# A change to a kernel

A Trainium2 kernel in Tile. Each change is traced through the code before it is run; then its result is given, and at the end why.

## The inputs

From the reference program:

~~~python
D_MODEL = 1024
BATCH = 1
SEQ = 1024
DEPTH = 1
DEC_BATCH = 8
DEC_SEQ = 1
PAST_LEN = 8192
PAGE_SIZE = 128
D_MIX = 2 * D_MODEL
HGRN_HEADS = 8
HGRN_DK = 128
HGRN_DV = 128
D_HGRN = HGRN_HEADS * HGRN_DV
HGRN_CHUNK = 64
SSM_HEADS = 16
SSM_HEAD_DIM = 64
D_SSM = SSM_HEADS * SSM_HEAD_DIM
SSM_STATE = 128
SSM_GROUPS = 2
SSM_CONV = 4
SSM_CHUNK = 128
CONV_DIM = D_SSM + 2 * SSM_GROUPS * SSM_STATE
DT_MIN = 0.001
DT_MAX = 0.1
D_FF = 2816
FFN_CONV = 3
EPS = 1e-6
IN_SIZES = (HGRN_HEADS * HGRN_DK, HGRN_HEADS * HGRN_DK, D_HGRN, D_HGRN, D_SSM, CONV_DIM, SSM_HEADS)
D_IN = sum(IN_SIZES)
kernel_name = 'hymba_hgrn2_mamba2_convffn_step'
~~~

The reference program's inputs, by name, type and shape:

~~~text
x_prompt: float32 [1, 1024, 1024]
x_sample: float32 [8, 1, 1024]
state_hgrn: float32 [1, 8, 8, 128, 128]
state_ssm: float32 [1, 8, 16, 64, 128]
state_conv_ssm: float32 [1, 8, 3, 1536]
state_conv_ffn: float32 [1, 8, 2, 2816]
norm1_w: float32 [1, 1024]
w_in: float32 [1, 1024, 6672]
hgrn_lb: float32 [2, 1024]
hgrn_norm_w: float32 [1, 128]
ssm_conv_w: float32 [1, 4, 1536]
ssm_conv_b: float32 [1, 1536]
ssm_dt_bias: float32 [1, 16]
ssm_a_log: float32 [1, 16]
ssm_d: float32 [1, 16]
ssm_norm_w: float32 [1, 1024]
w_out: float32 [1, 2048, 1024]
norm2_w: float32 [1, 1024]
w_up: float32 [1, 1024, 5632]
ffn_conv_w: float32 [1, 3, 2816]
ffn_conv_b: float32 [1, 2816]
w_down: float32 [1, 2816, 1024]
final_norm_w: float32 [1024]
~~~

## The kernel

This version passes the check below.

~~~python
from contextlib import ExitStack
import concourse.bass as bass
import concourse.tile as tile
from concourse import mybir
from concourse._compat import with_exitstack
from concourse.masks import make_identity
F32 = mybir.dt.float32
F32R = mybir.dt.float32r
U8 = mybir.dt.uint8
AF = mybir.ActivationFunctionType
ALU = mybir.AluOpType
PSUM = bass.MemoryType.PSUM
DRAM = bass.MemoryType.DRAM
P = 128
DM = 1024
T = 1024
ND = 8
NT = T + ND
CH = 344
NCH = 3
KT = DM // P
H = 8
SH = 16
CHUNK = 128
NC = T // CHUNK
DFF = 2816
FT = DFF // P
XT = 12
EPS = 1e-6
UW = 1060
RND = 4
NBANK = {"mx": 4, "nx": 1}
HW = NT // 2
QW = HW // 2
TAGS = {"hT": (NT, 16), "big": (1056, 10), "e": (UW, 2), "z": (384, 4), "g": (NT, 1), "s": (HW, 13),
        "d": (HW, 4), "ld": (512, 2)}
OFF_Q, OFF_F, OFF_I, OFF_G = 0, 1024, 2048, 3072
OFF_Z, OFF_X, OFF_DT = 4096, 5120, 6656
@with_exitstack
def hybrid_layer(
    ctx: ExitStack, tc: tile.TileContext,
    x_prompt, x_sample, state_hgrn, state_ssm, state_conv_ssm, state_conv_ffn,
    norm1_w, w_in, hgrn_lb, hgrn_norm_w, ssm_conv_w, ssm_conv_b, ssm_dt_bias,
    ssm_a_log, ssm_d, ssm_norm_w, w_out, norm2_w, w_up, ffn_conv_w, ffn_conv_b,
    w_down, final_norm_w,
    y_prompt, y_sample, hgrn_prompt, hgrn_sample, ssm_prompt, ssm_sample,
    cs_prompt, cs_sample, cf_prompt, cf_sample,
):
    nc = tc.nc
    V, A, G, PE, SP = nc.vector, nc.scalar, nc.gpsimd, nc.tensor, nc.sync
    const = ctx.enter_context(tc.tile_pool(name="const", bufs=1))
    wpool = ctx.enter_context(tc.tile_pool(name="wpool", bufs=2))
    small = ctx.enter_context(tc.tile_pool(name="small", bufs=2))
    psmm = ctx.enter_context(tc.tile_pool(name="psmm", bufs=3, space=PSUM))
    psmx = ctx.enter_context(tc.tile_pool(name="psmx", bufs=5, space=PSUM))
    dram = ctx.enter_context(tc.tile_pool(name="dscr", bufs=1, space=DRAM))
    cnt = [0]
    def nm(s):
        cnt[0] += 1
        return f"{s}_{cnt[0]}"
    work = ctx.enter_context(tc.tile_pool(name="work", bufs=1))
    def tl(tag, name, dt=F32):
        w, n = TAGS[tag]
        return work.tile([P, w], dt, tag=tag, bufs=n, name=nm(name))
    def half(name):
        return tl("s", name)[:, :512]
    def bank(s, tag="mx"):
        return psmx.tile([P, 512], F32, tag=tag, bufs=NBANK[tag], name=nm(s))
    def mm(out, lhsT, rhs, start=True, stop=True):
        PE.matmul(out, lhsT, rhs, start=start, stop=stop)
    xT_d = dram.tile([KT, P, NT], F32, name="xT_d")
    hT_hi = [tl("hT", "hh", F32R) for _ in range(KT)]
    hT_lo = [tl("hT", "hl", F32R) for _ in range(KT)]
    xtm = []
    def load_x(i):
        n = P if i < 8 else ND
        xt = tl("big", "xt")[:, :DM]
        SP.dma_start(xt[:n], x_prompt[0, i * P:(i + 1) * P, :] if i < 8 else x_sample[:, 0, :])
        xtm.append((xt, i * P, n))
    def first_norm(tiles):
        xs = []
        for i in tiles:
            xt, t0, n = xtm[i]
            xn = [half("xn"), half("xn")]
            ss = small.tile([P, 4], F32, tag="ss", bufs=4, name=nm("ss"))
            for i in range(2):
                A.activation(xn[i][:n], xt[:n, i * 512:(i + 1) * 512], AF.Square, accum_out=ss[:n, i:i + 1])
            V.tensor_tensor(ss[:n, 2:3], ss[:n, 0:1], ss[:n, 1:2], op=ALU.add)
            A.activation(ss[:n, 3:4], ss[:n, 2:3], AF.Sqrt, bias=epsc[:n], scale=1.0 / DM)
            V.reciprocal(ss[:n, 3:4], ss[:n, 3:4])
            for i in range(2):
                V.tensor_scalar(xn[i][:n], xt[:n, i * 512:(i + 1) * 512], ss[:n, 3:4], None, op0=ALU.mult)
            xs.append((xn, t0, n))
        c0, c1 = xs[0][1], xs[-1][1] + xs[-1][2]
        for k in range(KT):
            tp = bank("tp")
            for xn, t0, n in xs:
                PE.transpose(tp[:, t0 - c0:t0 - c0 + n], xn[k // 4][:n, (k % 4) * P:(k % 4 + 1) * P], ident[:n, :n])
            A.activation(hT_hi[k][:, c0:c1], tp[:, :c1 - c0], AF.Copy, scale=col("n1", k))
            V.scalar_tensor_tensor(hT_lo[k][:, c0:c1], tp[:, :c1 - c0], col("n1", k),
                                   hT_hi[k][:, c0:c1].bitcast(F32), op0=ALU.mult, op1=ALU.subtract)
    def residual(tiles):
        c0 = xtm[tiles[0]][1]
        c1 = xtm[tiles[-1]][1] + xtm[tiles[-1]][2]
        for k in range(KT):
            tp = bank("xtp")
            for i in tiles:
                xt, t0, n = xtm[i]
                PE.transpose(tp[:, t0 - c0:t0 - c0 + n], xt[:n, k * P:(k + 1) * P], ident[:n, :n])
            xr = tl("z", "xr")[:, :c1 - c0]
            V.tensor_copy(xr, tp[:, :c1 - c0])
            SP.dma_start(xT_d[k, :, c0:c1], xr)
    ident = const.tile([P, P], F32, name="ident")
    make_identity(nc, ident)
    ones = const.tile([P, P], F32, name="ones")
    G.memset(ones, 1.0)
    tri = const.tile([P, P], F32, name="tri")
    G.affine_select(tri, ones, pattern=[[1, P]], compare_op=ALU.is_ge, fill=0.0, base=0, channel_multiplier=-1)
    epsc = const.tile([P, 1], F32, name="epsc")
    G.memset(epsc, EPS)
    def block_lower(dst, src, b):
        G.affine_select(
            dst.rearrange("p (c t) -> p c t", t=b), src.rearrange("p (c t) -> p c t", t=b),
            pattern=[[b, P // b], [0, b]], compare_op=ALU.is_gt, fill=0.0, base=0, channel_multiplier=-1)
    mge8 = const.tile([P, P], F32, name="mge8")
    block_lower(mge8, ones, 8)
    lowf = tl("e", "lowf")[:, :4 * P].rearrange("p (a t) -> p a t", t=P)
    block_lower(lowf[:, 1, :], ones, 1)
    block_lower(lowf[:, 2, :], ones, 2)
    block_lower(lowf[:, 3, :], ones, 4)
    mlev = const.tile([P, 3, P], U8, name="mlev")
    for i in range(3):
        nxt = lowf[:, i + 2, :] if i < 2 else mge8
        V.tensor_tensor(mlev[:, i, :], lowf[:, i + 1, :], nxt, op=ALU.subtract)
    vrows = tl("e", "vrows")[:, :2 * P].rearrange("p (a t) -> p a t", t=P)
    G.memset(vrows, 0.0)
    vlay = {}
    def vec(name, ap2d, half, row):
        n = ap2d.shape[0]
        G.dma_start(vrows[row:row + n, half, :], ap2d)
        vlay[name] = half * P + row
        return row + n
    for i in range(3):
        load_x(i)
    r = vec("n1", norm1_w[0].rearrange("(a b) -> a b", b=P), 0, 0)
    r = vec("lb", hgrn_lb.rearrange("r (a b) -> (r a) b", b=P), 0, r)
    r = vec("cw", ssm_conv_w[0].rearrange("r (a b) -> (r a) b", b=P), 0, r)
    r = vec("cb", ssm_conv_b[0].rearrange("(a b) -> a b", b=P), 0, r)
    r = vec("hn", hgrn_norm_w, 0, r)
    r = vec("sn", ssm_norm_w[0].rearrange("(a b) -> a b", b=P), 0, r)
    r = vec("n2", norm2_w[0].rearrange("(a b) -> a b", b=P), 0, r)
    r = vec("fw", ffn_conv_w[0].rearrange("r (a b) -> (r a) b", b=P), 1, 0)
    r = vec("fb", ffn_conv_b[0].rearrange("(a b) -> a b", b=P), 1, r)
    vps = bank("vps")
    for i in range(2):
        PE.transpose(vps[:, i * P:(i + 1) * P], vrows[:, i, :], ident)
    vcol = const.tile([P, 2 * P], F32, name="vcol")
    V.tensor_copy(vcol, vps[:, :2 * P])
    def col(name, i=0):
        c = vlay[name] + i
        return vcol[:, c:c + 1]
    for i in range(3, 9):
        load_x(i)
    for tiles in ((0, 1, 2), (3, 4, 5), (6, 7, 8)):
        first_norm(tiles)
        residual(tiles)
    def wload(src, kt, m=P):
        ws = wpool.tile([P, KT * P], F32, tag="ws", bufs=2, name=nm("ws"))
        wh = wpool.tile([P, KT * P], F32R, tag="wh", bufs=2, name=nm("wh"))
        wl = wpool.tile([P, KT * P], F32R, tag="wl", bufs=2, name=nm("wl"))
        n = kt * m
        SP.dma_start(ws[:, :n].rearrange("p (k m) -> p k m", m=m), src.rearrange("(k p) m -> p k m", p=P))
        A.copy(wh[:, :n], ws[:, :n])
        V.tensor_tensor(wl[:, :n], ws[:, :n], wh[:, :n].bitcast(F32), op=ALU.subtract)
        return (wh[:, :n].rearrange("p (k m) -> p k m", m=m), wl[:, :n].rearrange("p (k m) -> p k m", m=m))
    def prod(w, m0, m1, hi, lo, cs, s="mm"):
        ps = psmm.tile([P, 512], F32, tag="mm", name=nm(s))
        out = ps[:m1 - m0, :cs.stop - cs.start]
        kt = len(hi)
        for k in range(kt):
            mm(out, w[0][:, k, m0:m1], hi[k][:, cs], start=(k == 0), stop=False)
            mm(out, w[0][:, k, m0:m1], lo[k][:, cs], start=False, stop=False)
            mm(out, w[1][:, k, m0:m1], hi[k][:, cs], start=False, stop=(k == kt - 1))
        return out
    chunks = [slice(c * CH, (c + 1) * CH) for c in range(NCH)]
    def in_tile(off):
        w = wload(w_in[0, :, off:off + P], KT)
        for c, cs in enumerate(chunks):
            yield c, cs, prod(w, 0, P, hT_hi, hT_lo, cs)
    def conv_state(src2d, nrow, ntile, name):
        out = const.tile([P, ntile, nrow], F32, name=name)
        for j0 in range(0, ntile, 4):
            nj = min(4, ntile - j0)
            rt = half("rt")
            SP.dma_start(rt[:nrow, :nj * P], src2d[:, j0 * P:(j0 + nj) * P])
            ps = bank("cst", "nx")
            for j in range(nj):
                PE.transpose(ps[:, j * nrow:(j + 1) * nrow], rt[:nrow, j * P:(j + 1) * P], ident[:nrow, :nrow])
            V.tensor_copy(out[:, j0:j0 + nj, :], ps[:, :nj * nrow].rearrange("p (j r) -> p j r", r=nrow))
        return out
    bufT = conv_state(state_conv_ssm[0].rearrange("b r d -> (b r) d"), 24, XT, "bufT")
    Xg = [[None] * 4 for _ in range(2)]
    BT, CT, S = [None, None], [None, None], [None, None]
    last11 = const.tile([P, XT, 11], F32, name="last11")
    mix_d = dram.tile([16, P, NT], F32, name="mix_d")
    bc_d = dram.tile([4, ND, P], F32, name="bc_d")
    def conv_tail(acc, ext, nw, wname, bname, j, ntile, n):
        V.tensor_scalar(acc[:, :n], ext[:, :n], col(wname, j), col(bname, j), op0=ALU.mult, op1=ALU.add)
        for q in range(1, nw):
            V.scalar_tensor_tensor(acc[:, :n], ext[:, q:q + n], col(wname, q * ntile + j), acc[:, :n],
                                   op0=ALU.mult, op1=ALU.add)
    def xbc_tile(j):
        ext = tl("e", "ext")
        G.memset(ext[:, 0:3], 0.0)
        dreg = ext[:, 3 + T:3 + T + 32].rearrange("p (b r) -> p b r", r=4)
        G.tensor_copy(dreg[:, :, 0:3], bufT[:, j, :].rearrange("p (b r) -> p b r", r=3))
        for c, cs, ps in in_tile(OFF_X + j * P):
            e = min(cs.stop, T)
            A.copy(ext[:, 3 + cs.start:3 + e], ps[:, :e - cs.start])
            if c == 2:
                V.tensor_copy(dreg[:, :, 3:4], ps[:, T - cs.start:].unsqueeze(2))
                V.tensor_copy(last11[:, j, :], ps[:, CH - 11:])
        n = T + 32
        acc = tl("big", "xbc")
        conv_tail(acc, ext, 4, "cw", "cb", j, XT, n)
        A.activation(acc[:, :T], acc[:, :T], AF.Silu)
        A.activation(acc[:, T:NT], acc[:, T + 3:T + 32:4], AF.Silu)
        return acc
    def ssm_in(g):
        BT[g] = xbc_tile(8 + g)
        CT[g] = xbc_tile(10 + g)
        for i in range(4):
            Xg[g][i] = xbc_tile(g * 4 + i)
    ssm_in(0)
    wdt_s = tl("e", "wdt_s")[:, :KT * 16].rearrange("p (k m) -> p k m", m=16)
    wdt = const.tile([P, KT, 32], F32R, name="wdt")
    SP.dma_start(wdt_s, w_in[0, :, OFF_DT:OFF_DT + 16].rearrange("(k p) m -> p k m", p=P))
    A.copy(wdt[:, :, 0:16], wdt_s)
    V.tensor_tensor(wdt[:, :, 16:32], wdt_s, wdt[:, :, 0:16].bitcast(F32), op=ALU.subtract)
    dtr = tl("e", "dtr")
    G.memset(dtr[:, :NT], 0.0)
    for c, cs in enumerate(chunks):
        ps = psmm.tile([P, 512], F32, tag="mm", name=nm("dt"))
        for k in range(KT):
            mm(ps[:32, :CH], wdt[:, k, :], hT_hi[k][:, cs], start=(k == 0), stop=False)
            mm(ps[:32, :CH], wdt[:, k, :], hT_lo[k][:, cs], start=False, stop=(k == KT - 1))
        A.copy(dtr[:32, cs], ps[:32, :CH])
    sel = const.tile([P, 16], F32, name="sel")
    G.memset(sel, 0.0)
    V.tensor_tensor(sel, ident[:, 0:16], ident[:, 16:32], op=ALU.add)
    dps = bank("dps", "nx")
    NDT = 9 * 16
    for i in range(9):
        n = P if i < 8 else ND
        if i == 8:
            V.memset(dps[:, 128:NDT], 0.0)
        mm(dps[:n, i * 16:(i + 1) * 16], dtr[:, i * P:i * P + n], sel)
    bias_bc = const.tile([P, 16], F32, name="bias_bc")
    SP.dma_start(bias_bc, ssm_dt_bias.to_broadcast([P, 16]))
    alog_bc = const.tile([P, 16], F32, name="alog_bc")
    SP.dma_start(alog_bc, ssm_a_log.to_broadcast([P, 16]))
    d_bc = const.tile([P, 8], F32, name="d_bc")
    for h2 in range(2):
        SP.dma_start(d_bc[h2 * 64:(h2 + 1) * 64, :],
                     ssm_d.rearrange("o (j h) -> o h j", h=2)[:, h2, :].to_broadcast([64, 8]))
    def bc16(ap, n):
        return ap.unsqueeze(1).to_broadcast([P, n, 16])
    dt = const.tile([P, NDT], F32, name="dt")
    dt3 = dt.rearrange("p (c h) -> p c h", h=16)
    spx = tl("e", "spx")[:, :4 * NDT].rearrange("p (a t) -> p a t", t=NDT)
    xx, ee, s1, s2 = (spx[:, i, :] for i in range(4))
    V.tensor_tensor(xx.rearrange("p (c h) -> p c h", h=16), dps[:, :NDT].rearrange("p (c h) -> p c h", h=16),
                    bc16(bias_bc, 9), op=ALU.add)
    V.tensor_scalar(ee, xx, -1.0, None, op0=ALU.mult)
    V.tensor_tensor(ee, ee, xx, op=ALU.min)
    A.activation(ee, ee, AF.Exp)
    V.tensor_scalar(s1, ee, 2.0, None, op0=ALU.add)
    V.reciprocal(s1, s1)
    V.tensor_tensor(s1, s1, ee, op=ALU.mult)
    V.tensor_tensor(s2, s1, s1, op=ALU.mult)
    NTERM = 9
    V.tensor_scalar(ee, s2, 2.0 / (2 * NTERM + 1), 2.0 / (2 * NTERM - 1), op0=ALU.mult, op1=ALU.add)
    for i in range(NTERM - 2, -1, -1):
        V.tensor_tensor(ee, ee, s2, op=ALU.mult)
        V.tensor_scalar(ee, ee, 2.0 / (2 * i + 1), None, op0=ALU.add)
    V.tensor_tensor(ee, ee, s1, op=ALU.mult)
    V.scalar_tensor_tensor(dt, xx, 0.0, ee, op0=ALU.max, op1=ALU.add)
    av = const.tile([P, NDT], F32, name="av")
    A.activation(alog_bc, alog_bc, AF.Exp)
    V.tensor_scalar(alog_bc, alog_bc, -1.0, None, op0=ALU.mult)
    V.tensor_tensor(av.rearrange("p (c h) -> p c h", h=16), dt3, bc16(alog_bc, 9), op=ALU.mult)
    cps = bank("cps", "nx")
    mm(cps[:, 0:P], tri, av[:, 0:P])
    mm(cps[:, P:2 * P], ones, av[:, 0:P])
    cst = const.tile([P, P], F32, name="cst")
    V.tensor_copy(cst, cps[:, 0:P])
    dec = const.tile([P, P], F32, name="dec")
    V.tensor_tensor(dec, cps[:, P:2 * P], cst, op=ALU.subtract)
    A.activation(dec, dec, AF.Exp)
    etot = const.tile([P, P], F32, name="etot")
    A.activation(etot, cps[:, P:2 * P], AF.Exp)
    csT_ps = bank("csT", "nx")
    PE.transpose(csT_ps[:, 0:P], cst, ident)
    csT = tl("e", "csT")[:, :2 * P].rearrange("p (a t) -> p a t", t=P)
    A.copy(csT[:, 0, :], csT_ps[:, 0:P])
    A.activation(csT[:, 1, :], csT_ps[:, 0:P], AF.Exp)
    cs_d = dram.tile([2, P, P], F32, name="cs_d")
    for i in range(2):
        SP.dma_start(cs_d[i], csT[:, i, :])
    ddx = const.tile([ND, 2, 16], F32, name="ddx")
    V.tensor_copy(ddx[:, 0, :], dt[:ND, P:NDT])
    A.activation(ddx[:, 1, :], av[:ND, P:NDT], AF.Exp)
    dd_ps = bank("dd", "nx")
    PE.transpose(dd_ps[:32, :ND], ddx.rearrange("p a h -> p (a h)"), ident[:ND, :ND])
    ddT = const.tile([32, ND], F32, name="ddT")
    V.tensor_copy(ddT, dd_ps[:32, :ND])
    dd_d = dram.tile([2, 16, ND], F32, name="dd_d")
    SP.dma_start(dd_d.rearrange("a h b -> (a h) b"), ddT)
    ddb = const.tile([P, 2, 8, ND], F32, name="ddb")
    for a in range(2):
        for h2 in range(2):
            SP.dma_start(ddb[h2 * 64:(h2 + 1) * 64, a],
                         dd_d[a].rearrange("(j h) b -> h j b", h=2)[h2:h2 + 1].to_broadcast([64, 8, ND]))
    def ssd_step(g, c):
        tsl = slice(c * P, (c + 1) * P)
        hc = c * 16 + g * 8
        def b64(t):
            return t[:, hc:hc + 8].unsqueeze(2).to_broadcast([P, 8, 64])
        def h64(t):
            return t.rearrange("p (h q) -> p h q", q=64)
        bg = bank("bg")
        PE.transpose(bg[:, 0:P], BT[g][:, tsl], ident)
        mm(bg[:, P:2 * P], BT[g][:, tsl], CT[g][:, tsl])
        bt = small.tile([P, 2, P], F32, tag="bt", name=nm("bt"))
        A.copy(bt[:, 0, :], bg[:, 0:P])
        V.tensor_tensor(bt[:, 1, :], bg[:, P:2 * P], tri, op=ALU.mult)
        xp = bank("xp")
        for i in range(4):
            PE.transpose(xp[:, i * P:(i + 1) * P], Xg[g][i][:, tsl], ident)
        xdt, xde = half("xdt"), half("xde")
        V.tensor_tensor(h64(xdt), h64(xp), b64(dt), op=ALU.mult)
        G.tensor_tensor(h64(xde), h64(xdt), b64(dec), op=ALU.mult)
        yd = bank("yd")
        for q in range(2):
            csb = half("csb")
            csb3 = csb.rearrange("p (h l) -> p h l", l=P)
            h0 = hc + q * 4
            SP.dma_start(csb, cs_d[0, h0:h0 + 4, :].rearrange("h l -> (h l)").unsqueeze(0).to_broadcast([P, 512]))
            for h in range(4):
                V.tensor_scalar(csb3[:, h, :], csb3[:, h, :], cst[:, h0 + h:h0 + h + 1], 0.0,
                                op0=ALU.subtract, op1=ALU.min)
            A.activation(csb, csb, AF.Exp)
            V.tensor_tensor(csb3, csb3, bt[:, 1:2, :].to_broadcast([P, 4, P]), op=ALU.mult)
            for h in range(4):
                hh = q * 4 + h
                mm(yd[(hh % 2) * 64:(hh % 2) * 64 + 64, (hh // 2) * P:(hh // 2 + 1) * P],
                   xdt[:, hh * 64:(hh + 1) * 64], csb3[:, h, :])
        Xc = [Xg[g][i][:, tsl] for i in range(4)]
        for i in range(4):
            V.scalar_tensor_tensor(Xc[i], Xc[i], d_bc[:, g * 4 + i:g * 4 + i + 1],
                                   yd[:, i * P:(i + 1) * P], op0=ALU.mult, op1=ALU.add)
        if c:
            ecs = half("ecs")
            ecs3 = ecs.rearrange("p (j l) -> p j l", l=P)
            for h2 in range(2):
                SP.dma_start(ecs3[h2 * 64:(h2 + 1) * 64],
                             cs_d[1, hc:hc + 8, :].rearrange("(j h) l -> h j l", h=2)[h2:h2 + 1]
                             .to_broadcast([64, 4, P]))
            yo = bank("yo")
            for i in range(4):
                mm(yo[:, i * P:(i + 1) * P], S[g][:, i * P:(i + 1) * P], CT[g][:, tsl])
            V.tensor_tensor(ecs, yo, ecs, op=ALU.mult)
            for i in range(4):
                G.tensor_tensor(Xc[i], Xc[i], ecs3[:, i, :], op=ALU.add)
        st = bank("st")
        mm(st, bt[:, 0, :], xde)
        if c:
            Sn = half("S")
            G.tensor_tensor(h64(Sn), h64(S[g]), b64(etot), op=ALU.mult)
            V.tensor_tensor(Sn, Sn, st, op=ALU.add)
        else:
            Sn = half("S")
            V.tensor_copy(Sn, st)
        S[g] = Sn
    def ssm_state_out(g):
        ps = bank("sT")
        for i in range(4):
            PE.transpose(ps[:, i * P:(i + 1) * P], S[g][:, i * P:(i + 1) * P], ident)
        so = half("so")
        V.tensor_copy(so, ps)
        SP.dma_start(ssm_prompt[0, 0, g * 8:(g + 1) * 8].rearrange("(i h) p n -> (h p) i n", h=2),
                     so.rearrange("p (i n) -> p i n", n=P))
    def d4(t):
        return t.rearrange("p (b n) -> p b n", n=P)
    def cb(t):
        return t.unsqueeze(2).to_broadcast([P, 4, P])
    def decode_bc(g):
        bcps = bank("bc", "nx")
        for i, src in enumerate((BT[g], CT[g])):
            PE.transpose(bcps[:ND, i * P:(i + 1) * P], src[:, T:NT], ident)
        bcr = small.tile([ND, 2 * P], F32, tag="bcr", bufs=1, name=nm("bcr"))
        V.tensor_copy(bcr, bcps[:ND, :2 * P])
        SP.dma_start(bc_d[2 * g:2 * g + 2].rearrange("i b n -> b i n"), bcr.rearrange("b (i n) -> b i n", n=P))
    def ssm_decode(g):
        for i in range(4):
            j = g * 4 + i
            xdd = small.tile([P, 2, ND], F32, tag="xdd", name=nm("xdd"))
            xdec = Xg[g][i][:, T:NT]
            V.tensor_tensor(xdd[:, 0, :], xdec, ddb[:, 0, j, :], op=ALU.mult)
            for b0 in (0, 4):
                bs = slice(b0, b0 + 4)
                Bb, Cb = tl("d", "Bb")[:, :512], tl("d", "Cb")[:, :512]
                for t_, r in ((Bb, 2 * g), (Cb, 2 * g + 1)):
                    SP.dma_start(t_, bc_d[r, bs].rearrange("b n -> (b n)").unsqueeze(0).to_broadcast([P, 512]))
                Sd = tl("ld", "Sd")
                SP.dma_start(d4(Sd), state_ssm[0, bs, 2 * j:2 * j + 2].rearrange("b h p n -> (h p) b n"))
                G.tensor_tensor(d4(Sd), d4(Sd), cb(ddb[:, 1, j, bs]), op=ALU.mult)
                V.tensor_tensor(d4(Bb), d4(Bb), cb(xdd[:, 0, bs]), op=ALU.mult)
                V.tensor_tensor(Sd, Sd, Bb, op=ALU.add)
                SP.dma_start(ssm_sample[0, bs, 2 * j:2 * j + 2].rearrange("b h p n -> (h p) b n"), d4(Sd))
                G.tensor_tensor(Cb, Sd, Cb, op=ALU.mult)
                V.tensor_reduce(xdd[:, 1, bs], d4(Cb), axis=mybir.AxisListType.X, op=ALU.add)
            V.scalar_tensor_tensor(xdec, xdec, d_bc[:, j:j + 1], xdd[:, 1, :], op0=ALU.mult, op1=ALU.add)
    def rstd_of(dst, ps, n):
        A.activation(dst, ps, AF.Sqrt, bias=epsc, scale=1.0 / n)
        V.reciprocal(dst, dst)
    def ssm_gate(g):
        acc = tl("g", "gacc")
        for i in range(4):
            j = g * 4 + i
            for c, cs, ps in in_tile(OFF_Z + j * P):
                Y = Xg[g][i][:, cs]
                sz = tl("z", "sz")[:, :CH]
                A.activation(sz, ps, AF.Silu)
                V.tensor_tensor(Y, Y, sz, op=ALU.mult)
                if i == 0:
                    A.activation(acc[:, cs], Y, AF.Square)
                else:
                    A.activation(sz, Y, AF.Square)
                    G.tensor_tensor(acc[:, cs], acc[:, cs], sz, op=ALU.add)
        for c, cs in enumerate(chunks):
            ps = bank("ms", "nx")
            mm(ps[:, :CH], ones, acc[:, cs])
            rstd_of(acc[:, cs], ps[:, :CH], 512)
        for i in range(4):
            j = g * 4 + i
            Y = Xg[g][i][:, :NT]
            V.scalar_tensor_tensor(Y, Y, col("sn", j), acc[:, :NT], op0=ALU.mult, op1=ALU.mult)
            SP.dma_start(mix_d[8 + j], Y)
    def ssm_conv_state():
        for j0 in range(0, XT, 4):
            ps = bank("l11", "nx")
            for j in range(4):
                PE.transpose(ps[:11, j * P:(j + 1) * P], last11[:, j0 + j, :], ident)
            csr = small.tile([16, 512], F32, tag="csr", bufs=1, name=nm("csr"))
            V.tensor_copy(csr[:11, :512], ps[:11, :])
            cl = slice(j0 * P, (j0 + 4) * P)
            SP.dma_start(cs_prompt[0, 0, :, cl], csr[0:3, :512])
            SP.dma_start(cs_sample[0, :, 2, cl], csr[3:11, :512])
        SP.dma_start(cs_sample[0, :, 0:2, :], state_conv_ssm[0, :, 1:3, :])
    def ssd(g):
        for c in range(NC):
            ssd_step(g, c)
        ssm_state_out(g)
    ssd(0)
    decode_bc(0)
    ssm_in(1)
    ssd(1)
    decode_bc(1)
    ssm_decode(0)
    ssm_gate(0)
    lbt = const.tile([P, 4, 8], F32, name="lbt")
    lo0, lo1 = vlay["lb"], vlay["lb"] + 8
    V.tensor_tensor(lbt[:, 0, :], vcol[:, lo0:lo0 + 8], vcol[:, lo1:lo1 + 8], op=ALU.max)
    V.tensor_tensor(lbt[:, 1, :], vcol[:, lo0:lo0 + 8], lbt[:, 0, :], op=ALU.subtract)
    V.tensor_tensor(lbt[:, 2, :], vcol[:, lo1:lo1 + 8], lbt[:, 0, :], op=ALU.subtract)
    A.activation(lbt[:, 1:3, :], lbt[:, 1:3, :], AF.Exp)
    V.tensor_tensor(lbt[:, 3, :], lbt[:, 1, :], lbt[:, 2, :], op=ALU.add)
    V.reciprocal(lbt[:, 3, :], lbt[:, 3, :])
    V.tensor_tensor(lbt[:, 0, :], lbt[:, 1, :], lbt[:, 3, :], op=ALU.mult)
    V.tensor_scalar(lbt[:, 1, :], lbt[:, 0, :], -1.0, 1.0, op0=ALU.mult, op1=ALU.add)
    eye8 = const.tile([P, ND, ND], F32, name="eye8")
    G.memset(eye8, 1.0)
    G.affine_select(eye8, eye8, pattern=[[1, ND], [-1, ND]], compare_op=ALU.is_equal, fill=0.0, base=0,
                    channel_multiplier=0)
    vd_d = dram.tile([H, ND, P], F32, name="vd_d")
    def m4(m):
        return m.unsqueeze(1).to_broadcast([P, 4, P])
    blk = [slice(i * P, (i + 1) * P) for i in range(4)]
    def head(h):
        f, k, q, v, sg = (tl("big", n) for n in ("f", "k", "q", "v", "sg"))
        for c, cs, ps in in_tile(OFF_F + h * P):
            A.activation(f[:, cs], ps, AF.Sigmoid)
        V.tensor_scalar(f[:, :NT], f[:, :NT], lbt[:, 1, h:h + 1], lbt[:, 0, h:h + 1], op0=ALU.mult, op1=ALU.add)
        V.tensor_scalar(k[:, :NT], f[:, :NT], -1.0, 1.0, op0=ALU.mult, op1=ALU.add)
        for c, cs, ps in in_tile(OFF_Q + h * P):
            A.activation(q[:, cs], ps, AF.Silu)
        for c, cs, ps in in_tile(OFF_I + h * P):
            A.copy(v[:, cs], ps)
        dps = bank("vd", "nx")
        PE.transpose(dps[:ND, :P], v[:, T:NT], ident)
        vd = small.tile([ND, P], F32, tag="vd", name=nm("vd"))
        V.tensor_copy(vd, dps[:ND, :P])
        SP.dma_start(vd_d[h], vd)
        qb = small.tile([P, ND, ND], F32, tag="qb", name=nm("qb"))
        V.tensor_tensor(qb, eye8, q[:, T:NT].unsqueeze(2).to_broadcast([P, ND, ND]), op=ALU.mult)
        ops = bank("od", "nx")
        for b0 in (0, 4):
            bs = slice(b0, b0 + 4)
            ds = slice(T + b0, T + b0 + 4)
            Sd, vb = tl("ld", "Sh"), tl("d", "vb")[:, :512]
            SP.dma_start(d4(Sd), state_hgrn[0, bs, h].rearrange("b k v -> k b v"))
            SP.dma_start(vb, vd_d[h, bs].rearrange("b n -> (b n)").unsqueeze(0).to_broadcast([P, 512]))
            G.tensor_tensor(d4(vb), d4(vb), cb(k[:, ds]), op=ALU.mult)
            V.tensor_tensor(d4(Sd), d4(Sd), cb(f[:, ds]), op=ALU.mult)
            G.tensor_tensor(Sd, Sd, vb, op=ALU.add)
            SP.dma_start(hgrn_sample[0, bs, h].rearrange("b k v -> k b v"), d4(Sd))
            for b in range(4):
                mm(ops[:ND, :P], qb[:, b0 + b, :], d4(Sd)[:, b, :], start=(b0 + b == 0), stop=(b0 + b == ND - 1))
        odr = small.tile([ND, P], F32, tag="odr", name=nm("odr"))
        V.tensor_copy(odr, ops[:ND, :P])
        dps = bank("odp", "nx")
        PE.transpose(dps[:, :ND], odr, ident[:ND, :ND])
        od = small.tile([P, 2, ND], F32, tag="dsq", name=nm("od"))
        V.tensor_copy(od[:, 0, :], dps[:, :ND])
        A.activation(od[:, 1, :], dps[:, :ND], AF.Square)
        dps = bank("dms", "nx")
        mm(dps[:, :ND], ones, od[:, 1, :])
        rstd_of(od[:, 1, :], dps[:, :ND], P)
        qh, kh, fh = ([t[:, hf * 512:(hf + 1) * 512] for hf in range(2)] for t in (q, k, f))
        vt, am, tt, ms, kt, SS, sq, big = ([None, None] for _ in range(8))
        for hf in range(2):
            vt[hf] = half("vt")
            ps = bank("vtp")
            for i in range(4):
                PE.transpose(ps[:, blk[i]], v[:, hf * 512 + i * P:hf * 512 + (i + 1) * P], ident)
            A.copy(vt[hf], ps)
        def scores(hf, s):
            ps = bank(s)
            for i in range(4):
                mm(ps[:, blk[i]], kh[hf][:, blk[i]], qh[hf][:, blk[i]])
            return ps
        for hf in range(2):
            am[hf], tt[hf] = half("am"), half("tt")
            ps = scores(hf, "a0")
            V.tensor_tensor(d4(am[hf]), d4(ps), m4(ident), op=ALU.mult)
            V.tensor_tensor(qh[hf], qh[hf], fh[hf], op=ALU.mult)
        Tc, toff = list(fh), 0
        for lv in range(7):
            hh = 1 << lv
            nb = 512 // (2 * hh)
            for hf in range(2):
                if lv < 3:
                    ps = scores(hf, "al")
                    V.copy_predicated(d4(am[hf]), m4(mlev[:, lv, :]), d4(ps))
                elif lv == 3:
                    big[hf] = scores(hf, "a8")
                else:
                    for i in range(4):
                        for b in range(P // (2 * hh)):
                            s0 = b * 2 * hh
                            mm(big[hf][s0:s0 + hh, i * P + s0 + hh:i * P + s0 + 2 * hh],
                               kh[hf][:, i * P + s0:i * P + s0 + hh], qh[hf][:, i * P + s0 + hh:i * P + s0 + 2 * hh])
                    if lv == 6:
                        ms[hf] = half("ms")
                        V.tensor_tensor(d4(ms[hf]), d4(big[hf]), m4(mge8), op=ALU.mult)
                        G.tensor_tensor(am[hf], am[hf], ms[hf], op=ALU.add)
                q4 = qh[hf].rearrange("p (n two h) -> p n two h", two=2, h=hh)
                k4 = kh[hf].rearrange("p (n two h) -> p n two h", two=2, h=hh)
                T3 = Tc[hf].rearrange("p (n two) -> p n two", two=2)
                V.tensor_tensor(k4[:, :, 0, :], k4[:, :, 0, :], T3[:, :, 1:2].to_broadcast([P, nb, hh]), op=ALU.mult)
                V.tensor_tensor(q4[:, :, 1, :], q4[:, :, 1, :], T3[:, :, 0:1].to_broadcast([P, nb, hh]), op=ALU.mult)
                Tn = tt[hf][:, toff:toff + nb]
                V.tensor_tensor(Tn, T3[:, :, 0], T3[:, :, 1], op=ALU.mult)
                Tc[hf] = Tn
            toff += nb
        for hf in range(2):
            kt[hf] = half("kt")
            ps = bank("ktp")
            for i in range(4):
                PE.transpose(ps[:, blk[i]], kh[hf][:, blk[i]], ident)
            A.copy(kt[hf], ps)
        Sprev, before = None, [[], []]
        for hf in range(2):
            SS[hf] = half("SS")
            ps = bank("kv")
            for i in range(4):
                mm(ps[:, blk[i]], kt[hf][:, blk[i]], vt[hf][:, blk[i]])
            for i in range(4):
                before[hf].append(Sprev)
                if Sprev is None:
                    V.tensor_copy(SS[hf][:, blk[i]], ps[:, blk[i]])
                else:
                    V.scalar_tensor_tensor(SS[hf][:, blk[i]], Sprev, Tc[hf][:, i:i + 1], ps[:, blk[i]],
                                           op0=ALU.mult, op1=ALU.add)
                Sprev = SS[hf][:, blk[i]]
        SP.dma_start(hgrn_prompt[0, 0, h], Sprev)
        for c, cs, ps in in_tile(OFF_G + h * P):
            A.activation(sg[:, cs], ps, AF.Silu)
        for hf in range(2):
            oh = sg[:, hf * 512:(hf + 1) * 512]
            ps = bank("o")
            for i in range(4):
                mm(ps[:, blk[i]], vt[hf][:, blk[i]], am[hf][:, blk[i]], stop=before[hf][i] is None)
                if before[hf][i] is not None:
                    mm(ps[:, blk[i]], before[hf][i], qh[hf][:, blk[i]], start=False)
            sq[hf] = half("sq")
            A.activation(sq[hf], ps, AF.Square)
            V.scalar_tensor_tensor(oh, ps, col("hn"), oh, op0=ALU.mult, op1=ALU.mult)
            ps = bank("hms")
            mm(ps, ones, sq[hf])
            rstd_of(sq[hf], ps, P)
            G.tensor_tensor(oh, oh, sq[hf], op=ALU.mult)
        oh = sg[:, T:NT]
        V.scalar_tensor_tensor(oh, od[:, 0, :], col("hn"), oh, op0=ALU.mult, op1=ALU.mult)
        V.tensor_tensor(oh, oh, od[:, 1, :], op=ALU.mult)
        SP.dma_start(mix_d[h], sg[:, :NT])
    for h in range(H):
        head(h)
        if h == 0:
            ssm_decode(1)
            ssm_gate(1)
            ssm_conv_state()
    xT = [None] * KT
    def split(src, hi, lo):
        A.copy(hi, src)
        V.tensor_tensor(lo, src, hi.bitcast(F32), op=ALU.subtract)
    for r0 in (8, 12, 0, 4):
        hi, lo = [], []
        for k in range(4):
            hi.append(tl("hT", "mh", F32R))
            lo.append(tl("hT", "ml", F32R))
        for c, cs in enumerate(chunks):
            for k in range(4):
                mt = tl("z", "mt")[:, :CH]
                SP.dma_start(mt, mix_d[r0 + k, :, cs])
                split(mt, hi[k][:, cs], lo[k][:, cs])
        for m in range(0, KT, 2):
            w = wload(w_out[0, r0 * P:(r0 + 4) * P, m * P:(m + 2) * P], 4, 2 * P)
            for mm_ in range(2):
                if r0 == 8:
                    xT[m + mm_] = tl("big", "x1")
                    SP.dma_start(xT[m + mm_][:, :NT], xT_d[m + mm_])
                for c, cs in enumerate(chunks):
                    ps = prod(w, mm_ * P, (mm_ + 1) * P, hi, lo, cs)
                    V.tensor_tensor(xT[m + mm_][:, cs], xT[m + mm_][:, cs], ps, op=ALU.add)
    rst = tl("g", "n2r")
    u_hi, u_lo = [], []
    for k in range(KT):
        hi, lo = tl("hT", "uh", F32R), tl("hT", "ul", F32R)
        for c, cs in enumerate(chunks):
            A.activation(hi[:, cs], xT[k][:, cs], AF.Copy, scale=col("n2", k))
            V.scalar_tensor_tensor(lo[:, cs], xT[k][:, cs], col("n2", k), hi[:, cs].bitcast(F32),
                                   op0=ALU.mult, op1=ALU.subtract)
            if k == 0:
                A.activation(rst[:, cs], xT[k][:, cs], AF.Square)
            else:
                sq = tl("z", "n2sq")[:, :CH]
                A.activation(sq, xT[k][:, cs], AF.Square)
                G.tensor_tensor(rst[:, cs], rst[:, cs], sq, op=ALU.add)
        u_hi.append(hi)
        u_lo.append(lo)
    for c, cs in enumerate(chunks):
        ps = bank("n2ms", "nx")
        mm(ps[:, :CH], ones, rst[:, cs])
        rstd_of(rst[:, cs], ps[:, :CH], DM)
    fbufT = conv_state(state_conv_ffn[0].rearrange("b r d -> (b r) d"), 16, FT, "fbufT")
    last10 = const.tile([P, FT, 10], F32, name="last10")
    def ff_tile(j):
        ext = tl("e", "fext")
        G.memset(ext[:, 0:2], 0.0)
        dreg = ext[:, 2 + T:2 + T + 24].rearrange("p (b r) -> p b r", r=3)
        G.tensor_copy(dreg[:, :, 0:2], fbufT[:, j, :].rearrange("p (b r) -> p b r", r=2))
        w = wload(w_up[0, :, j * P:(j + 1) * P], KT)
        for c, cs in enumerate(chunks):
            ps = prod(w, 0, P, u_hi, u_lo, cs)
            e = min(cs.stop, T)
            V.tensor_tensor(ext[:, 2 + cs.start:2 + e], ps[:, :e - cs.start], rst[:, cs.start:e], op=ALU.mult)
            if c == 2:
                V.tensor_tensor(dreg[:, :, 2:3], ps[:, T - cs.start:].unsqueeze(2), rst[:, T:NT].unsqueeze(2),
                                op=ALU.mult)
                V.tensor_tensor(last10[:, j, :], ps[:, CH - 10:], rst[:, NT - 10:NT], op=ALU.mult)
        n = T + 24
        cacc = tl("e", "fcv")
        conv_tail(cacc, ext, 3, "fw", "fb", j, FT, n)
        A.activation(ext[:, :T], cacc[:, :T], AF.Silu)
        A.activation(ext[:, T:NT], cacc[:, T + 2:T + 24:3], AF.Silu)
        G.tensor_tensor(ext[:, :NT], ext[:, :NT], rst[:, :NT], op=ALU.mult)
        w = wload(w_up[0, :, DFF + j * P:DFF + (j + 1) * P], KT)
        for c, cs in enumerate(chunks):
            ps = prod(w, 0, P, u_hi, u_lo, cs)
            V.tensor_tensor(ext[:, cs], ext[:, cs], ps, op=ALU.mult)
        tags = ["d"] if j % RND == RND - 1 else ["s"]
        act = []
        for i in range(2):
            hi, lo = tl(tags[0], "ah", F32R), tl(tags[0], "al", F32R)
            split(ext[:, i * HW:(i + 1) * HW], hi, lo)
            act.append((hi, lo))
        return act
    quarters = [slice(c * QW, (c + 1) * QW) for c in range(4)]
    def down(w, kt, msl, acts, c):
        ps = psmm.tile([P, 512], F32, tag="mm", name=nm("dn"))[:, :QW]
        qs = slice((c % 2) * QW, (c % 2 + 1) * QW)
        for k in range(kt):
            hi, lo = acts[k][c // 2]
            wh, wl = w(k)
            mm(ps, wh[:, msl], hi[:, qs], start=(k == 0), stop=False)
            mm(ps, wh[:, msl], lo[:, qs], start=False, stop=False)
            mm(ps, wl[:, msl], hi[:, qs], start=False, stop=(k == kt - 1))
        return ps
    for r0 in range(0, FT, RND):
        nk = min(RND, FT - r0)
        acts = [ff_tile(r0 + i) for i in range(nk)]
        rows = slice(r0 * P, (r0 + nk) * P)
        if r0 + nk < FT:
            for m in range(0, KT, 2):
                wh, wl = wload(w_down[0, rows, m * P:(m + 2) * P], nk, 2 * P)
                for i in range(2):
                    for c, cs in enumerate(quarters):
                        ps = down(lambda k: (wh[:, k, :], wl[:, k, :]), nk, slice(i * P, (i + 1) * P), acts, c)
                        V.tensor_tensor(xT[m + i][:, cs], xT[m + i][:, cs], ps, op=ALU.add)
    for j0 in range(0, FT, 4):
        nj = min(4, FT - j0)
        ps = bank("l10", "nx")
        for j in range(nj):
            PE.transpose(ps[:10, j * P:(j + 1) * P], last10[:, j0 + j, :], ident)
        cfr = small.tile([16, 512], F32, tag="csr", bufs=1, name=nm("cfr"))
        V.tensor_copy(cfr[:10, :nj * P], ps[:10, :nj * P])
        cl = slice(j0 * P, (j0 + nj) * P)
        SP.dma_start(cf_prompt[0, 0, :, cl], cfr[0:2, :nj * P])
        SP.dma_start(cf_sample[0, :, 1, cl], cfr[2:10, :nj * P])
    SP.dma_start(cf_sample[0, :, 0, :], state_conv_ffn[0, :, 1, :])
    fw = tl("big", "fw")
    SP.dma_start(fw[:, :DM], final_norm_w.unsqueeze(0).to_broadcast([P, DM]))
    wd = []
    for k in range(nk):
        ws = wpool.tile([P, KT * P], F32, tag="ws", bufs=2, name=nm("ws"))
        SP.dma_start(ws, w_down[0, (FT - nk + k) * P:(FT - nk + k + 1) * P, :])
        hi, lo = tl("hT", "wdh", F32R), tl("hT", "wdl", F32R)
        split(ws, hi[:, :DM], lo[:, :DM])
        wd.append((hi, lo))
    t0 = 0
    for c, cs in enumerate(quarters):
        for m in range(KT):
            ps = down(lambda k: wd[k], nk, slice(m * P, (m + 1) * P), acts, c)
            V.tensor_tensor(xT[m][:, cs], xT[m][:, cs], ps, op=ALU.add)
        while t0 < NT and min(t0 + P, NT) <= cs.stop:
            n = min(P, NT - t0)
            tb = [bank("fin"), bank("fin")]
            ss = small.tile([P, 4], F32, tag="ss", bufs=4, name=nm("fss"))
            ot = tl("e", "ot")[:, :DM]
            for k in range(KT):
                PE.transpose(tb[k // 4][:n, blk[k % 4]], xT[k][:, t0:t0 + n], ident)
            for i in range(2):
                A.activation(ot[:n, i * 512:(i + 1) * 512], tb[i][:n, :], AF.Square, accum_out=ss[:n, i:i + 1])
            V.tensor_tensor(ss[:n, 2:3], ss[:n, 0:1], ss[:n, 1:2], op=ALU.add)
            A.activation(ss[:n, 3:4], ss[:n, 2:3], AF.Sqrt, bias=epsc[:n], scale=1.0 / DM)
            V.reciprocal(ss[:n, 3:4], ss[:n, 3:4])
            for i in range(2):
                V.scalar_tensor_tensor(ot[:n, i * 512:(i + 1) * 512], tb[i][:n, :], ss[:n, 3:4],
                                       fw[:n, i * 512:(i + 1) * 512], op0=ALU.mult, op1=ALU.mult)
            SP.dma_start(y_prompt[0, t0:t0 + n, :] if t0 < T else y_sample[:, 0, :], ot[:n])
            t0 += n
_INS = ['x_prompt', 'x_sample', 'state_hgrn', 'state_ssm', 'state_conv_ssm', 'state_conv_ffn',
        'norm1_w', 'w_in', 'hgrn_lb', 'hgrn_norm_w', 'ssm_conv_w', 'ssm_conv_b', 'ssm_dt_bias',
        'ssm_a_log', 'ssm_d', 'ssm_norm_w', 'w_out', 'norm2_w', 'w_up', 'ffn_conv_w', 'ffn_conv_b',
        'w_down', 'final_norm_w']
_OUTS = [(1, 1024, 1024), (8, 1, 1024), (1, 1, 8, 128, 128), (1, 8, 8, 128, 128), (1, 1, 16, 64, 128),
         (1, 8, 16, 64, 128), (1, 1, 3, 1536), (1, 8, 3, 1536), (1, 1, 2, 2816), (1, 8, 2, 2816)]
def kernel(**inputs):
    import numpy as _np
    import concourse.bacc as _bacc
    import concourse.tile as _tile
    from concourse import mybir as _mybir
    from concourse.bass_utils import run_bass_kernel_spmd as _run
    nc = _bacc.Bacc("TRN2", target_bir_lowering=False, num_devices=1)
    arrays, args = {}, []
    for name in _INS:
        a = _np.ascontiguousarray(inputs[name])
        arrays[f"in_{name}_dram"] = a
        args.append(nc.dram_tensor(f"in_{name}_dram", a.shape, _mybir.dt.from_np(a.dtype), kind="ExternalInput").ap())
    for i, shape in enumerate(_OUTS):
        args.append(nc.dram_tensor(f"out_{i}_dram", shape, _mybir.dt.float32, kind="ExternalOutput").ap())
    with _tile.TileContext(nc) as tc:
        hybrid_layer(tc, *args)
    r = _run(nc, [arrays], core_ids=[0])
    return tuple(r.results[0][f"out_{i}_dram"] for i in range(len(_OUTS)))
~~~

## The check

Each version is built for the chip and then run in the instruction-level simulator with its race detector on. The run must end, and the outputs must be finite and agree with the reference within bounds. A version can fail by a data race, a semaphore race, a deadlock, NaN or inf, wrong values, a read of memory that it has not written, or a refusal by the build. The simulator fills memory that was never written with NaN and refuses most reads of bytes that still belong to an earlier tile. Tile gives a tile its slot at its first write; tiles of one tag take their slots in the order in which the code first writes them, while other ready work may be reordered; a deadlock over slots is found when the kernel is built.

## Change 1, to the kernel above

~~~diff
--- before.py
+++ after.py
@@ -122,16 +122,12 @@
         G.affine_select(
             dst.rearrange("p (c t) -> p c t", t=b), src.rearrange("p (c t) -> p c t", t=b),
             pattern=[[b, P // b], [0, b]], compare_op=ALU.is_gt, fill=0.0, base=0, channel_multiplier=-1)
-    mge8 = const.tile([P, P], F32, name="mge8")
-    block_lower(mge8, ones, 8)
     lowf = tl("e", "lowf")[:, :4 * P].rearrange("p (a t) -> p a t", t=P)
-    block_lower(lowf[:, 1, :], ones, 1)
-    block_lower(lowf[:, 2, :], ones, 2)
-    block_lower(lowf[:, 3, :], ones, 4)
-    mlev = const.tile([P, 3, P], U8, name="mlev")
-    for i in range(3):
-        nxt = lowf[:, i + 2, :] if i < 2 else mge8
-        V.tensor_tensor(mlev[:, i, :], lowf[:, i + 1, :], nxt, op=ALU.subtract)
+    for i in range(4):
+        block_lower(lowf[:, i, :], ones, 1 << i)
+    mlev = const.tile([P, 4, P], U8, name="mlev")
+    V.tensor_tensor(mlev[:, :3, :], lowf[:, :3, :], lowf[:, 1:, :], op=ALU.subtract)
+    V.tensor_copy(mlev[:, 3, :], lowf[:, 3, :])
     vrows = tl("e", "vrows")[:, :2 * P].rearrange("p (a t) -> p a t", t=P)
     G.memset(vrows, 0.0)
     vlay = {}
@@ -294,6 +290,8 @@
     mm(cps[:, P:2 * P], ones, av[:, 0:P])
     cst = const.tile([P, P], F32, name="cst")
     V.tensor_copy(cst, cps[:, 0:P])
+    cneg = const.tile([P, P], F32, name="cneg")
+    V.tensor_scalar(cneg, cst, -1.0, None, op0=ALU.mult)
     dec = const.tile([P, P], F32, name="dec")
     V.tensor_tensor(dec, cps[:, P:2 * P], cst, op=ALU.subtract)
     A.activation(dec, dec, AF.Exp)
@@ -347,10 +345,8 @@
             h0 = hc + q * 4
             SP.dma_start(csb, cs_d[0, h0:h0 + 4, :].rearrange("h l -> (h l)").unsqueeze(0).to_broadcast([P, 512]))
             for h in range(4):
-                V.tensor_scalar(csb3[:, h, :], csb3[:, h, :], cst[:, h0 + h:h0 + h + 1], 0.0,
-                                op0=ALU.subtract, op1=ALU.min)
-            A.activation(csb, csb, AF.Exp)
-            V.tensor_tensor(csb3, csb3, bt[:, 1:2, :].to_broadcast([P, 4, P]), op=ALU.mult)
+                A.activation(csb3[:, h, :], csb3[:, h, :], AF.Exp, bias=cneg[:, h0 + h:h0 + h + 1])
+            V.scalar_tensor_tensor(csb3, csb3, 1.0, bt[:, 1:2, :].to_broadcast([P, 4, P]), op0=ALU.min, op1=ALU.mult)
             for h in range(4):
                 hh = q * 4 + h
                 mm(yd[(hh % 2) * 64:(hh % 2) * 64 + 64, (hh // 2) * P:(hh // 2 + 1) * P],
@@ -528,13 +524,15 @@
         mm(dps[:, :ND], ones, od[:, 1, :])
         rstd_of(od[:, 1, :], dps[:, :ND], P)
         qh, kh, fh = ([t[:, hf * 512:(hf + 1) * 512] for hf in range(2)] for t in (q, k, f))
-        vt, am, tt, ms, kt, SS, sq, big = ([None, None] for _ in range(8))
+        vt, am, tt, kt, SS, sq, big = ([None, None] for _ in range(7))
         for hf in range(2):
             vt[hf] = half("vt")
             ps = bank("vtp")
             for i in range(4):
                 PE.transpose(ps[:, blk[i]], v[:, hf * 512 + i * P:hf * 512 + (i + 1) * P], ident)
             A.copy(vt[hf], ps)
+        def second(t, hh):
+            return t.rearrange("p (n two h) -> p n two h", two=2, h=hh)[:, :, 1, :]
         def scores(hf, s):
             ps = bank(s)
             for i in range(4):
@@ -551,8 +549,12 @@
             nb = 512 // (2 * hh)
             for hf in range(2):
                 if lv < 3:
-                    ps = scores(hf, "al")
-                    V.copy_predicated(d4(am[hf]), m4(mlev[:, lv, :]), d4(ps))
+                    ps = bank("al")[:, :256].rearrange("p (i n h) -> p i n h", i=4, h=hh)
+                    for i in range(4):
+                        mm(ps[:, i], kh[hf][:, blk[i]], second(qh[hf][:, blk[i]], hh))
+                    mk = second(mlev[:, lv, :], hh).unsqueeze(1).to_broadcast([P, 4, 64 // hh, hh])
+                    amv = am[hf].rearrange("p (i n two h) -> p i n two h", i=4, two=2, h=hh)[:, :, :, 1, :]
+                    V.copy_predicated(amv, mk, ps)
                 elif lv == 3:
                     big[hf] = scores(hf, "a8")
                 else:
@@ -562,9 +564,7 @@
                             mm(big[hf][s0:s0 + hh, i * P + s0 + hh:i * P + s0 + 2 * hh],
                                kh[hf][:, i * P + s0:i * P + s0 + hh], qh[hf][:, i * P + s0 + hh:i * P + s0 + 2 * hh])
                     if lv == 6:
-                        ms[hf] = half("ms")
-                        V.tensor_tensor(d4(ms[hf]), d4(big[hf]), m4(mge8), op=ALU.mult)
-                        G.tensor_tensor(am[hf], am[hf], ms[hf], op=ALU.add)
+                        V.copy_predicated(d4(am[hf]), m4(mlev[:, 3, :]), d4(big[hf]))
                 q4 = qh[hf].rearrange("p (n two h) -> p n two h", two=2, h=hh)
                 k4 = kh[hf].rearrange("p (n two h) -> p n two h", two=2, h=hh)
                 T3 = Tc[hf].rearrange("p (n two) -> p n two", two=2)
~~~

### Trace

**Step 1. Hunks in order.**
- Hunk 1: `mge8` goes; `lowf` (tag "e") is filled in planes 0 to 3; `mlev` grows from [P,3,P] to [P,4,P] in U8, plane 3 being the block-8 mask.
- Hunk 2: a new const tile `cneg` [P,P], the negated `cst`.
- Hunk 3: in `ssd_step`, four VectorE subtract-and-min instructions become four ScalarE `Exp` with `bias=cneg[...]`; the clamp moves after the exponential, inside one `scalar_tensor_tensor`.
- Hunk 4: the list `ms` goes; a helper `second` is added.
- Hunk 5: levels 0 to 2 compute only second-half columns, 256 columns of a bank tagged "mx", and a `copy_predicated` goes into a strided view of `am`.
- Hunk 6: at level 6 `ms`, its product and the GpSimd add are replaced by a `copy_predicated` with mask plane 3.

**Step 2. Do the masks keep their values?** `block_lower` keeps the source where b·c − p > 0, with c = t // b. Plane i now has b = 1 << i: 1, 2, 4, 8. `lowf[:, :3, :]` minus `lowf[:, 1:, :]` pairs (1,2), (2,4), (4,8), each [P,3,P], because `lowf` is cut to `:4 * P` and so has exactly four planes. The old code paired the same three, in planes 1, 2, 3 and `mge8`. The differences are 0 or 1, since b-floor(t) ≥ 2b-floor(t), so U8 holds them. Plane 3 is a copy of the b = 8 mask. All four planes are written by GpSimd before VectorE reads them, and Tile orders that pair. No remaining line names `mge8`: its two readers were the `nxt` line and the level 6 product, both removed.

**Step 3. Is a one of `mlev[:, lv]` ever in a first-half column?** A one needs hh·(t // hh) > p and 2hh·(t // 2hh) ≤ p. If t lies in the first half of its 2hh block, the two floors are equal and both conditions cannot hold. For hh = 1, t = 5, p = 4: 5 > 4 and 4 ≤ 4, a one, and t is odd. For hh = 4, t = 6: both floors are 4 and 0, p in 0..3 gives a one, with t in 4..7, the second half. Dropping first-half columns therefore loses no copied element.

**Step 4. Shapes and indices of the new score block.** At hh = 1, `bank("al")[:, :256]` becomes [P,4,64,1]; at hh = 2, [P,4,32,2]; at hh = 4, [P,4,16,4]. `ps[:, i]` is [P,64/hh,hh], columns 64i to 64i+63. The moving operand `second(qh[hf][:, blk[i]], hh)` splits 128 as n·2·hh with n = 64/hh and takes index 1: the same shape, and its column order (n, h) agrees with the output. `mk` is [P,n,hh], unsqueezed and broadcast to [P,4,64 // hh,hh]. `amv` takes column i·128 + n·2hh + hh + h. All three run over (i, n, h), so element for element they match. The last trip, lv = 2, i = 3, n = 15, h = 3, gives am column 384 + 120 + 4 + 3 = 511, the end of the 512-column view.

**Step 5. Are the operands legal?** The matmul writes fp32, 64 columns in one 2 KiB bank; input and output remain F32. A strided moving operand changes only element steps along the partition, while dim 0 still steps one row. `copy_predicated` has three free dims at most, one tensor input from PSUM (`ps`) and the mask in SBUF, so the limit of one PSUM tensor input in the Trainium skill's "PSUM — Partial Sum Buffer" holds. All operands start at partition 0, so no quadrant mismatch arises.

**Step 6. Can four `start=True` matmuls in one bank spoil each other?** Each clears the bits of the whole bank, not the data, and each is a complete group on disjoint columns. Nothing accumulates afterwards, so the earlier 64 columns keep their sums. Only those 256 written columns are read; columns 256 to 511 of the bank are never touched.

**Step 7. Is `am` defined, and is copying at level 6 the same as adding?** The level 0 preamble writes `am` in full as score times identity. Levels 0 to 2 place values only inside 8-blocks. Where 8·(t // 8) > p, p is in an earlier 8-block, so `am` is 0 there, and 0 + big equals big. `big` is written in full at lv 3, and lv 4 to 6 overwrite sub-blocks before the copy in that same trip. The old add ran on GpSimd; VectorE now writes `am`, and the later `mm(..., am[hf][:, blk[i]], ...)` depends on it through Tile.

**Step 8. Slots and space.** Tag "s" loses two short-lived tiles per head and gains none; "mx" gets the same number of banks as before, one per call. No new holder enters a cycle of waits. Space is tight, so it is summed: work is 66048 + 42240 + 8512 + 6144 + 4128 + 27040 + 8320 + 4096 = 166528 bytes; wpool is 24576; small is about 8064; const, with `cneg` and the larger `mlev`, about 12.6 KB. The total is near 211,800 against about 208 KiB. `cneg` takes the 512 bytes that `mge8` gives up and `mlev` adds 128. It fits.

**Step 9. `cneg`.** `V.tensor_scalar(cneg, cst, -1.0, None, op0=ALU.mult)` follows the copy into `cst`; it fills all 128 columns before `ssd(0)`. `h0 + h` runs from 0 (c = 0, g = 0, q = 0) to 7·16 + 8 + 4 + 3 = 127, within range. The bias is a [P,1] operand, which ACTIVATE takes: exp(cs[l] − cs[s]), the old argument without the clamp.

**Step 10. What does the missing clamp do for l < s?** There cs[l] − cs[s] is positive, as the cumulative sum decreases. Over 128 rows it may pass 88: a step of dt·A = 0.8 gives about 100. The exponential may then be +inf in `csb`. The next instruction takes min(inf, 1.0) = 1 before `op1=ALU.mult` with `bt[:, 1]`, which is the score times `tri` and is zero where l < s. So 1·0 = 0, with no inf·0. NaN would need inf − inf, and both `csb` and `cst` are finite. For l ≥ s the exponential is at most 1, so the later min does not alter it beyond rounding. The infinity never reaches a matmul or a DMA. Whether the simulator objects to an inf in an intermediate is not shown, nor are the drawn `ssm_a_log` values; this is the one open risk.

**Step 11. Order in that hunk.** The DMA into `csb`, four ScalarE writes on disjoint columns, the VectorE min and multiply, then the matmuls: each edge is a tile dependency. The multiply runs in place with equal addresses for input and output.

**Step 12. Forecast.** No fault was followed to a failure. The masks, the half-column scores and the replaced add compute the same values. The riskiest new access is the unclamped `Exp`, closed numerically by `op0=ALU.min, op1=ALU.mult` with 1.0. If anything fails, it would be an inf on the way; a pass is expected.

Verdict before the run: it passes the check (chance of passing: 70 in 100).

### Result

The version produced NaN or inf.

~~~text
NonfiniteError: dt.float32@csb_199_1316_set+256:[[516, 128], [1, 128]]_acted has 363 nonfinite elements, 2.215576171875%
~~~

## Trying a fix

Step 10 found the overflow and left open whether the simulator objects. It does: `csb` offset 256 is h = 2, and 363 of its 128 × 128 values (2.2156%) are nonfinite. The clamp must precede `Exp`; `min(csb, cst)` plus `cneg` supplies it and keeps the bias form.

~~~diff
--- before.py
+++ after.py
@@ -345,4 +345,5 @@
             h0 = hc + q * 4
             SP.dma_start(csb, cs_d[0, h0:h0 + 4, :].rearrange("h l -> (h l)").unsqueeze(0).to_broadcast([P, 512]))
+            V.tensor_tensor(csb3, csb3, cst[:, h0:h0 + 4].unsqueeze(2).to_broadcast([P, 4, P]), op=ALU.min)
             for h in range(4):
                 A.activation(csb3[:, h, :], csb3[:, h, :], AF.Exp, bias=cneg[:, h0 + h:h0 + h + 1])
~~~

min(cs[l], cs[s]) − cs[s] equals min(cs[l] − cs[s], 0), so every `Exp` argument is at most 0 and its result is finite. The slice of `cst` ends at column 128, and no tile or byte is added. The in-place minimum uses equal addresses, as the old code did. The remaining risk is a fault in the `copy_predicated` views that this stop hid; their shapes and masks agree, so a pass is likely. Chance of passing: 88 in 100.

The patched version passed the check.

The run confirms that the minimum before `Exp` clears the nonfinite values and that the `copy_predicated` views agree with the reference in the same build; no hunk was tested alone, and the patched version was not run on a chip. The patch cures the overflow. It gives up a part of the change: one VectorE minimum per `q` returns, and `op0=ALU.min` with 1.0 is left with almost nothing to do.

## Why change 1 failed

The check's "NaN or inf" covers the activation's own output, as the message shows, and not only the kernel's outputs. Before the change, `op0=ALU.subtract, op1=ALU.min` with 0.0 kept each argument of `Exp` at or below 0.

On a chip, by the code's arithmetic, min(inf, 1) is 1 and `tri` makes the product 0, so only the checker likely objects. Not run; the value that `Exp` gives on overflow is an assumption.

The trace in hindsight. Step 10 reached the place and left open "Whether the simulator objects to an inf in an intermediate", but rested on "The infinity never reaches a matmul or a DMA". That sentence holds, but to expect a pass from it assumes that an infinity in the output of `Exp` itself is not counted.

The drawn `ssm_a_log` is not printed, so the overflow was not certain, but the step's own estimate of about 100 already exceeded the limit. Step 12 named the right risk and still forecast a pass, calling it "closed numerically".

The pass of the patched version agrees with steps 3, 4 and 7 on the masks, the half-column scores and the replaced add. Recounted, the work pool is 166,528 bytes and wpool 24,576, as step 8 has them.

To carry over. When a change moves a clamp from before an exponential to after it, bound the exponential's argument over the masked elements too. Under a check that counts non-finite values on the way, a later min or a zero mask does not excuse an overflow.
